# A change to a kernel

A Trainium2 kernel in raw Bass. Each change is traced through the code before it is run; then its result is given, and at the end why.

## The inputs

From the reference program:

~~~python
D_MODEL = 1024
BATCH = 1
SEQ = 512
DEPTH = 2
ATT_HEADS = 8
ATT_KV_HEADS = 2
HEAD_DIM = 64
IDX_HEADS = 8
IDX_DIM = 64
TOPK_MAX = 256
Q_BLOCK = 128
ROPE_THETA = 10000.0
RWKV_HEADS = 4
RWKV_HEAD = 64
RWKV_DECAY_LORA = 32
RWKV_A_LORA = 32
RWKV_MV_LORA = 32
RWKV_GATE_LORA = 64
RWKV_GN_EPS = 64e-5
GDN_HEADS = 4
GDN_HEAD = 64
GDN_CONV = 4
GDN_CHUNK = 64
D_FF = 2816
NORM_EPS = 1e-6
ATT_W = ATT_HEADS * HEAD_DIM
KV_W = ATT_KV_HEADS * HEAD_DIM
RWKV_W = RWKV_HEADS * RWKV_HEAD
GDN_W = GDN_HEADS * GDN_HEAD
MIX_W = ATT_W + RWKV_W + GDN_W
ATT_SPLITS = (ATT_W, KV_W, KV_W, IDX_HEADS * IDX_DIM, IDX_DIM, IDX_HEADS)
RWKV_SPLITS = (RWKV_W, RWKV_W, RWKV_W, RWKV_DECAY_LORA, RWKV_A_LORA, RWKV_GATE_LORA)
GDN_SPLITS = (GDN_W, GDN_W, GDN_W, GDN_W, GDN_HEADS, GDN_HEADS)
RWKV_IN = sum(RWKV_SPLITS)
GROUP_SPLITS = (sum(ATT_SPLITS), RWKV_IN, sum(GDN_SPLITS))
IN_W = sum(GROUP_SPLITS)
DEPTH_2 = 1
MEM_LEN = 256
EPS = 1e-6
FOX_HEADS = 8
FOX_HEAD_DIM = 64
TOP_K = 2
def setup_inputs(seed=0):
    out = dict(first_inputs(seed))
    for name, value in second_inputs(seed + 1).items():
        if name != "x":
            out[name + "_2"] = value
    return out
def setup_inputs(seed=0):
    import zlib
    import numpy as np
    out = dict(_drawn_inputs(seed))
    spreads = {}
    factors = {'att_q_norm': 7.054,
     'att_k_norm': 7.094,
     'rwkv_a0': 3.278,
     'rwkv_gn_w': 5.221,
     'rwkv_gn_b': 4.617,
     'rwkv_v0': 8.0,
     'rwkv_v_down': 7.445,
     'rwkv_v_up': 5.538,
     'gdn_o_norm': 4.659,
     'mem_norm_2': 8.0,
     'mix_norm_2': 4.607,
     'b_forget_2': 3.298,
     'w_alpha_up_2': 2.831,
     'b_alpha_2': 6.7,
     'fox_out_gain_2': 7.544,
     'gla_out_gain_2': 8.0,
     'cross_norm_2': 8.0,
     'moe_norm_2': 4.241,
     'b_router_group_2': 6.172,
     'b_router_expert_2': 28.024,
     'final_norm_2': 8.051}
    for name, (base, spread) in spreads.items():
        noise = np.random.default_rng([zlib.crc32(name.encode()), seed]).standard_normal(out[name].shape)
        drawn = base * np.exp(spread * noise) if base else spread * noise
        out[name] = jnp.asarray(drawn.astype(out[name].dtype))
    for name, factor in factors.items():
        out[name] = (out[name] * factor).astype(out[name].dtype)
    return out
~~~

## The kernel

This version passes the check below. Parts that the changes do not touch are left out, as marked.

~~~python
from contextlib import ExitStack
import concourse.bass as bass
from concourse import mybir
F32 = mybir.dt.float32
F32R = mybir.dt.float32r
U32 = mybir.dt.uint32
I32 = mybir.dt.int32
ALU = mybir.AluOpType
ACT = mybir.ActivationFunctionType
AX = mybir.AxisListType.X
P = 128
DEPTH, D, SEQ, D_FF = 2, 1024, 512, 2816
KC = D // P
NT = SEQ // P
# ... lines 15 to 26 left out
W_BUFS, LOOK, E_RING = 4, 3, 6
# ... lines 28 to 49 left out
    out, at = {}, 0
# ... lines 51 to 54 left out
CONST, NCONST = _columns([
    ("ident", P), ("ones", P), ("bones", P), ("rope", NT * 2 * HD), ("cmask", 4 * P), ("upper", P), ("lower", P),
    ("slower", P), ("supper", P), ("lev", 7 * P), ("levT", 7 * P), ("rank4", 4),
# ... lines 58 to 69 left out
    def step(self, *names):
        self.count += 1
        for name in names:
            assert name not in self.found, name
            self.found[name] = self.count
        return self.sem, 1
    def at(self, *name):
        return self.sem, 1 if self.value is None else self.value[name]
# ... lines 78 to 82 left out
    def wait_ge(self, *a, **k):
        return self
# ... lines 85 to 104 left out
def sweep(ap, n):
    return ap.unsqueeze(1).to_broadcast([P, n, ap.shape[-1]])
def two(ap):
    return ap.rearrange("p (c t) -> p c t", c=2)
def flat(ap):
    return ap.rearrange("p c t -> p (c t)")
# ... lines 111 to 118 left out
def build(nc, x_in, mem_in, const_in, w1_in, w2_in, y_out):
    with ExitStack() as ctx:
# ... lines 121 to 137 left out
        bank = [ctx.enter_context(nc.psum_tensor(f"bank{n}", [P, 512], F32)) for n in range(8)]
# ... lines 139 to 153 left out
        col = sb("col", 320)
# ... lines 155 to 169 left out
        def C(name, n=None):
            a, w = CONST[name]
            return const[:, a:a + w] if n is None else const[:, a + n * P:a + (n + 1) * P]
# ... lines 173 to 186 left out
        ident, ones, bones = C("ident"), C("ones"), C("bones")
# ... lines 188 to 206 left out
        for at, n, who in ((0, 17, pe), (17, 4, dve), (21, 2, dve), (23, 2, dve), (25, 1, pe)):
# ... lines 208 to 292 left out
        def mean_pe(e, tag, out):
            e.wait_ge(*pool.at("sum", tag, KC - 2))
            e.wait_ge(*act.at("square", tag, KC - 1))
            for t in range(NT):
                for n, part in enumerate((SUM, LAST)):
                    made = e.matmul(out[:, t:t + 1], part[:, t * P:(t + 1) * P], ones[:, 0:1], start=n == 0, stop=n == 1)
# ... lines 299 to 312 left out
        def norm_pe(e, tag, before=None):
            if before is not None:
                first = norm_order[tag][0]
                e.wait_ge(*dve.at("res", *before, first))
                for _ in range(2):
                    e.matmul(bank[first][:, :], ones, C("cmask"), start=True, stop=True)
# ... lines 319 to 474 left out
        def ffn_steps(key):
            for part, pairs in enumerate(FFN_PARTS):
                k, kd = part_slots(key, part)
                for i in range(3 * pairs):
                    gate = i // 2 if i < 2 * pairs and i % 2 else None
                    up = i // 2 - 1 if i and i <= 2 * pairs and i % 2 == 0 else None
                    more = k + i + 1 if i < 3 * pairs - 1 else part_slots(key, 1)[0] if part == 0 else None
                    yield (key, part), k, i, more, gate, up, i == 3 * pairs - 1
        def ffn_act(e, key, more_after):
            for unit, k, i, more, gate, up, end in ffn_steps(key):
                if more is None:
                    more = more_after
                if more is not None:
                    split_act(e, more)
# ... lines 489 to 495 left out
        def ffn_dve(e, key, more_after, nxt=None, gains=None):
            for unit, k, i, more, gate, up, end in ffn_steps(key):
# ... lines 498 to 500 left out
                if more is None:
                    more = more_after
                if more is not None:
                    split_dve(e, more)
# ... lines 505 to 538 left out
        def out_act(e, tag, k, count, more, done, ahead=0, begun=0):
# ... lines 540 to 549 left out
            if more is not None:
                split_act(e, more)
        def out_dve(e, tag, k, count, more, order, ahead=0, key=None, gains=None, ready=None, begun=0):
# ... lines 553 to 558 left out
            if more is not None:
                split_dve(e, more)
# ... lines 561 to 723 left out
        def inverse_dve(e, tag, R, B, part):
            for lv in range(1, 7):
                yield
                yield
                for i in range(2):
# ... lines 729 to 731 left out
                    e.copy_predicated(dst, sweep(C(mask, lv), 4).bitcast(U32), heads4(B[i][:, :])).then_inc(
# ... lines 733 to 737 left out
        def identities_pool(e, tag, R, part, ready):
            for wait in ready:
                e.wait_ge(*wait)
            for i in range(2):
                e.tensor_copy(R.T[:, i], sweep(ident, 4)).then_inc(*pool.step())
                e.tensor_copy(R.Tt[:, 2 * part + i], sweep(ident, 4)).then_inc(
# ... lines 744 to 882 left out
        def rwkv_room(l, A, S):
# ... lines 884 to 895 left out
            spilled = flat(xT)
            R.e_pos, R.e_neg, R.e_prev = (spilled[:, n * 2 * SEQ:(n + 1) * 2 * SEQ] for n in range(3))
            R.At, R.Bt, R.Kt, R.Rt = R.e_prev, flat(R.a_), R.e_neg, R.e_pos
            R.v_tok, R.b_tok, R.k_tok = (flat(x).rearrange("p (t n) -> p t n", t=NT) for x in (R.r_, R.k_, R.kk))
            free = flat(R.v_)
# ... lines 901 to 917 left out
        def masked(e, dst, b, mask, *name):
            for half in range(2):
                e.tensor_tensor(dst[:, 2 * half:2 * half + 2, :], pair(b[half]), sweep(mask, 2), ALU.mult).then_inc(
                    *dve.step(*([name] if half else [])))
        def first_level(e, dst, b, mask, *name):
            for half in range(2):
                e.copy_predicated(dst[:, 2 * half:2 * half + 2, :], sweep(mask, 2).bitcast(U32), pair(b[half])).then_inc(
# ... lines 925 to 927 left out
        def rwkv_pe(e, R):
# ... lines 929 to 966 left out
            for n, src in enumerate((flat(R.v_), R.Bt, R.Kt)):
# ... lines 968 to 1053 left out
        def rwkv_act(e, R):
# ... lines 1055 to 1088 left out
            e.activation(R.e_prev, R.e_prev, ACT.Exp).then_inc(*act.step(("e_prev", l)))
            e.activation(R.e_pos, R.cm, ACT.Exp).then_inc(*act.step(("e_pos", l)))
            e.activation(R.e_neg, R.cm, ACT.Exp, scale=-1.0).then_inc(*act.step(("e_neg", l)))
            e.activation(R.mid, R.mid, ACT.Exp).then_inc(*act.step(("mid", l)))
            e.activation(R.end, tiles(R.cm)[:, :, P - 1], ACT.Exp).then_inc(*act.step(("end", l)))
# ... lines 1094 to 1127 left out
        def rwkv_dve(e, R):
# ... lines 1129 to 1172 left out
            ldf = flat(R.ld)
            for n in range(8):
                e.tensor_tensor_scan(R.cm[:, n * P:(n + 1) * P], ones, ldf[:, n * P:(n + 1) * P], 0.0, ALU.mult,
# ... lines 1176 to 1185 left out
            af, kf, kkf, rf = flat(R.a_), flat(R.k_), flat(R.kk), flat(R.r_)
# ... lines 1187 to 1208 left out
            for part in range(2):
                for i in range(2):
# ... lines 1211 to 1214 left out
                    first_level(e, R.T[:, i], B, C("lev", 0), "T0", l, q)
                    yield
                    e.wait_ge(*pe.at("BA", l, q))
                    first_level(e, R.Tt[:, q], B, C("levT", 0), "start", tag, q)
# ... lines 1219 to 1221 left out
            for q in range(NT):
                for n, (mask, dst) in enumerate((("supper", R.AK), ("upper", R.RB), ("upper", R.RK))):
# ... lines 1224 to 1226 left out
                    masked(e, dst, B, C(mask), ("AK", "RB", "RK")[n], l, q)
# ... lines 1228 to 1269 left out
        def delta_room(l, A, S):
# ... lines 1271 to 1278 left out
            stat = col[:, 0:256].rearrange("p (n t h) -> p n t h", n=16, h=4)
            R.beta, R.g, R.gcum, R.egc, R.w_, R.x_, R.y4, R.nb, R.nbe, R.gl = (stat[:, n] for n in range(10))
            R.ea, R.stat = col[:, 256:260], col[:, 260:276]
            spilled = flat(xT)
            R.k_tok = spilled[:, 6 * SEQ:8 * SEQ].rearrange("p (t n) -> p t n", t=NT)
            R.vb = flat(R.v_).rearrange("p (t n) -> p t n", t=NT)
            projected = flat(xn)
# ... lines 1286 to 1295 left out
        def delta_pe(e, R):
            l, B, W = R.l, R.B, R.W
            tag = ("delta", l)
            qf, kf, vf = flat(R.q_), flat(R.k_), flat(R.v_)
# ... lines 1300 to 1308 left out
            e.matmul(B[0][:, 0:16], C("upper"), R.g, start=True, stop=True)
            e.matmul(B[0][:, 16:32], ones, R.g, start=True, stop=True).then_inc(*pe.step(("gc", l)))
# ... lines 1311 to 1324 left out
            for part in range(2):
                for i in range(2):
# ... lines 1327 to 1334 left out
                    for h in range(4):
                        made = e.matmul(R.D4[:, h * P:(h + 1) * P], R.g[:, q, h:h + 1].to_broadcast([P, P]), C("upper"),
# ... lines 1337 to 1360 left out
            for c in range(2):
                e.wait_ge(*dve.at("T", tag, 6, NT - 1))
                for q in range(NT):
                    for half in range(2):
                        h = 2 * half + c
                        made = e.matmul(B[c][half_of(half), q * P:(q + 1) * P],
                                        R.g[:, q, h:h + 1].to_broadcast([P, HD]), C("upper"), start=True, stop=True)
# ... lines 1368 to 1414 left out
        def delta_act(e, R):
# ... lines 1416 to 1430 left out
            e.activation(R.x_, R.x_, ACT.Exp).then_inc(*act.step())
            own(e, act)
            e.activation(R.x_, R.x_, ACT.Ln, bias=1.0).then_inc(*act.step())
            e.activation(R.ea, par1("a_log"), ACT.Exp).then_inc(*act.step(("softplus", l)))
# ... lines 1435 to 1437 left out
            e.activation(R.egc, R.gcum, ACT.Exp).then_inc(*act.step())
            e.activation(R.x_, R.x_, ACT.Exp).then_inc(*act.step())
            e.activation(R.gl, R.gl, ACT.Exp).then_inc(*act.step(("gl", l)))
# ... lines 1441 to 1450 left out
            for part in range(2):
                for i in range(2):
                    q = 2 * part + i
                    e.wait_ge(*dve.at("dec", l, q))
                    e.activation(R.dec, R.dec, ACT.Exp, scale=-1.0).then_inc(*act.step(("dec", l, q)))
# ... lines 1456 to 1466 left out
            for c in range(2):
                e.wait_ge(*pe.at("q_decay", l, c))
                e.activation(W[c], B[c][:, :], ACT.Exp).then_inc(*act.step(("q_decay", l, c)))
# ... lines 1470 to 1485 left out
        def delta_dve(e, R):
# ... lines 1487 to 1502 left out
            e.tensor_tensor(R.g, R.small[:, :, 12:16], sweep(par1("dt_bias"), NT), ALU.add).then_inc(*dve.step())
# ... lines 1504 to 1514 left out
            e.scalar_tensor_tensor(out=R.g, in0=R.w_, scalar=-1.0, in1=sweep(R.ea, NT), op0=ALU.mult,
# ... lines 1516 to 1519 left out
            e.tensor_copy(flat(R.gcum), B[0][:, 0:16]).then_inc(*dve.step())
            e.tensor_copy(flat(R.gl), B[0][:, 16:32]).then_inc(*dve.step())
# ... lines 1522 to 1539 left out
            for part in range(2):
                for i in range(2):
# ... lines 1542 to 1552 left out
                    e.tensor_tensor(R.dec, R.dec, sweep(C("lower"), 4), ALU.mult).then_inc(*dve.step())
# ... lines 1554 to 1570 left out
                    e.copy_predicated(R.T[:, i], sweep(C("lev", 0), 4).bitcast(U32), R.low).then_inc(*dve.step())
                    e.wait_ge(*act.at("Lt", l, q))
                    e.copy_predicated(R.Tt[:, q], sweep(C("levT", 0), 4).bitcast(U32), R.Lt[:, i]).then_inc(
# ... lines 1574 to 1617 left out
        def attention_room(l, A):
# ... lines 1619 to 1630 left out
            S.work = [S.late[:, 0:20 * HD], flat(mixed[:, 0:4, :])[:, 0:20 * HD]]
# ... lines 1632 to 1634 left out
            S.rope = C("rope").rearrange("p (t n) -> p t n", t=NT)
# ... lines 1636 to 1719 left out
        def attention_act(e, M, blocks, first, scale):
            tag, n = M.tag, len(blocks)
            for i in range(n + 2):
# ... lines 1723 to 1727 left out
                if i < n:
# ... lines 1729 to 1732 left out
                    if b.mask is None:
                        if g >= 2:
                            e.wait_ge(*pe.at("turn", tag, g - 2))
                        e.activation(p_row, M.SCORES[:, :b.width], ACT.Exp, bias=nm, scale=scale if b.scale is None else b.scale,
                                     accum_out=sm).then_inc(*act.step(("exp", tag, g), ("read", tag, g)))
                    else:
                        e.activation(p_row, p_row, ACT.Exp, bias=nm, scale=scale, accum_out=sm).then_inc(
# ... lines 1740 to 1801 left out
        def dsa_act(e, S):
# ... lines 1803 to 1813 left out
            e.activation(flat(S.stat), flat(S.stat), ACT.Sqrt, bias=eps[:, 0:1], scale=1.0 / HD).then_inc(
# ... lines 1815 to 1852 left out
        def dsa_pool(e, S):
            l = S.l
            for t in range(NT):
# ... lines 1856 to 1862 left out
                e.tensor_tensor(w3[:, :, 0:32], S.heads[:, t, :, 32:64], sweep(sin[:, 0:32], 20), ALU.mult).then_inc(
                    *pool.step())
                e.tensor_tensor(w3[:, :, 32:64], S.heads[:, t, :, 0:32], sweep(sin[:, 32:64], 20), ALU.mult).then_inc(
# ... lines 1866 to 1869 left out
        def dsa_dve(e, S):
# ... lines 1871 to 1877 left out
            e.reciprocal(flat(S.stat), flat(S.stat)).then_inc(*dve.step())
# ... lines 1879 to 1886 left out
            for t in range(NT):
# ... lines 1888 to 1893 left out
                e.tensor_tensor(S.o3, S.heads[:, t], sweep(S.rope[:, t, 0:HD], 20), ALU.mult).then_inc(*dve.step())
# ... lines 1895 to 1902 left out
            for q in range(NT):
                w = P * (q + 1)
                mask = C("cmask")[:, 4 * P - w:4 * P]
                keep, score, spare = S.keeps[q % 2][:, 0:w], S.score[:, :w], S.spare[:, :w]
                if q > 0:
# ... lines 1908 to 1931 left out
                    e.tensor_scalar(keep, score, S.thr, None, ALU.is_gt).then_inc(*dve.step())
# ... lines 1933 to 1939 left out
                    e.tensor_tensor_scan(spare, ones[:, 0:1].to_broadcast([P, w]), score, 0.0, ALU.mult,
# ... lines 1941 to 1978 left out
        def gla_room(F):
# ... lines 1980 to 1991 left out
            G.end, G.stat = col[:, 0:8], col2[:, 24:28]
# ... lines 1993 to 2085 left out
        def second_dve(e, F, G, N):
# ... lines 2087 to 2090 left out
            for n in range(4):
                e.wait_ge(*act.at("in2", G_GLA + n))
                e.tensor_scalar(G.gate[:, n, :], G.gate[:, n, :], par2("gla_gain")[:, n:n + 1], None, ALU.mult).then_inc(
                    *dve.step(*([("gates",)] if n == 3 else [])))
# ... lines 2095 to 2097 left out
        def tile_unit_pe(e, tag, q, wrk, heads, sums, stat, b, free):
# ... lines 2099 to 2102 left out
            for c in range(4):
                made = e.matmul(sums[:, n * c:n * c + n], wrk[:, c * P:(c + 1) * P], bones[:, 0:P:HD] if n == 2 else
                                ones[:, 0:1], start=True, stop=True)
# ... lines 2106 to 2142 left out
        def log_sigmoid_act(e, tag, s1):
            e.wait_ge(*dve.at("minus_abs", tag))
            e.activation(s1, s1, ACT.Exp).then_inc(*act.step())
            own(e, act)
            e.activation(s1, s1, ACT.Ln, bias=1.0).then_inc(*act.step(("log", tag)))
        def fox_blocks(F):
            blocks = []
            for q in range(NT):
                w = P * (q + 1)
                for h in range(8):
                    part = slice(HD * (h % 2), HD * (h % 2) + HD)
                    blocks.append(Block(
                        w, [(F.q_[part, h // 2, q * P:(q + 1) * P], F.k_[part, h // 2, 0:w]),
                            (ident[:, h:h + 1].to_broadcast([P, P]), F.cf[:, 0:w])],
                        C("cmask")[:, 4 * P - w:4 * P], lambda s, c=h // 2: F.v[:, s, c * P:(c + 1) * P], part,
# ... lines 2158 to 2187 left out
        def fox_dve(e, F):
# ... lines 2189 to 2192 left out
            e.tensor_tensor_scan(s1, ones[0:8, 0:1].to_broadcast([8, SEQ]), cf, 0.0, ALU.mult, ALU.add).then_inc(
# ... lines 2194 to 2279 left out
        def gla_act(e, G):
# ... lines 2281 to 2285 left out
            e.activation(G.ek, G.ek, ACT.Exp).then_inc(*act.step())
            e.activation(G.end, G.end, ACT.Exp).then_inc(*act.step(("to_end",)))
# ... lines 2288 to 2295 left out
            for lv in range(7):
                late, early = split_view(G.eq, lv)[:, :, 1, :], split_view(G.ek, lv)[:, :, 0, :]
                e.wait_ge(*dve.at("gap", lv, 0))
                e.activation(late, late, ACT.Exp).then_inc(*act.step(("gap", lv, 0)))
                e.wait_ge(*dve.at("gap", lv, 1))
                e.activation(early, early, ACT.Exp).then_inc(*act.step(("gap", lv, 1)))
# ... lines 2302 to 2305 left out
            e.activation(G.eq, G.cs, ACT.Exp).then_inc(*act.step(("q_decay",)))
# ... lines 2307 to 2316 left out
        def gla_dve(e, G):
# ... lines 2318 to 2326 left out
            for n in range(8):
                e.tensor_tensor_scan(cs[:, n * P:(n + 1) * P], ones, la[:, n * P:(n + 1) * P], 0.0, ALU.mult,
# ... lines 2329 to 2343 left out
            for q in range(NT):
                for half in range(2):
                    dst, src = pair_of(q, half)
                    e.wait_ge(*pe.at("pair", -1, q, half))
                    e.tensor_tensor(dst, src, sweep(ident, 2), ALU.mult).then_inc(*dve.step(("pair", -1, q, half)))
# ... lines 2349 to 2352 left out
            for lv in range(7):
# ... lines 2354 to 2371 left out
                mask = sweep(C("levT", lv), 2).bitcast(U32)
# ... lines 2373 to 2406 left out
        def memory_pe(e):
            for c in range(KC):
                e.wait_ge(*act.at("mem_sq", c))
                e.matmul(bank[4][:, :MEM], ones, tmp[2][:, c % 2 * MEM:(c % 2 + 1) * MEM], start=c == 0,
# ... lines 2411 to 2437 left out
                                           in1=rstd, op0=ALU.mult, op1=ALU.mult).then_inc(
                        *dve.step(*([("mem_normed",)] if c == KC - 1 else [])))
                yield
        def cross_room(F):
            X, A = Room(), Arena(4 * SLOT)
            X.k_, X.v = F.k_mem, F.v_mem
            X.q_ = A.take(4 * SEQ).rearrange("p (c t) -> p c t", c=4)
            X.plus, X.minus = col2[:, 100:104], col2[:, 104:108]
            X.attend = [softmax_room(("cross", n), A, banks, at) for n, banks, at in (
                (0, bank[5:8], 0), (1, bank[1:4], 8))]
            return X
        def cross_blocks(X, n):
            blocks = []
            for q in range(NT):
                for h in (n, n + 2):
                    b = Block(
                        MEM, [(X.q_[:, h, q * P:(q + 1) * P], X.k_[:, h, :])], None,
                        lambda s, h=h: X.v[:, s, h * P:(h + 1) * P], slice(0, P), mixed[:, h, q * P:(q + 1) * P])
                    b.scale, b.minus = X.plus[:, q:q + 1], X.minus[:, q:q + 1]
                    blocks.append(b)
            return blocks
        def cross_pe(e, X):
            gate_first_pe(e, "cross", XQ_AT, 0)
            gate_up_pe(e, XQ_AT + 1, 2, None)
            weave(*((1, attention_pe(e, X.attend[n], cross_blocks(X, n), 0, [act.at("cross_q", 3)])) for n in range(2)))
        def later(split, e, k):
            for _ in range(8):
                yield
            split(e, k)
        def cross_act(e, X):
            rows_act_in(e, "cross", par2("cross_norm"), [
                [dve.at("res", "mix2_out", 0, c)] + ([pe.at("down", ("mix2_out", 0), 7)] if c >= 6 else [])
                for c in range(KC)])
            split_act(e, XQ_AT + 1)
            root_act(e, "cross", side_of("cross"))
            for n in range(4):
                e.wait_ge(*pe.at("used", XQ_AT + n // 2))
                e.activation(X.q_[:, n, :], bank[n][:, :], ACT.Copy).then_inc(*act.step(("cross_q", n)))
                if n == 1:
                    split_act(e, XO_AT)
            weave(*((1, attention_act(e, X.attend[n], cross_blocks(X, n), 0, P ** -0.5)) for n in range(2)),
                  (1, later(split_act, e, XO_AT + 1)))
        def cross_dve(e, X):
            split_dve(e, XQ_AT + 1)
            root_dve(e, "cross")
            own(e, dve)
            e.tensor_scalar(X.plus, rstd_col, P ** -0.5, None, ALU.mult).then_inc(*dve.step())
            e.tensor_scalar(X.minus, rstd_col, -P ** -0.5, None, ALU.mult).then_inc(*dve.step())
            split_dve(e, XO_AT)
            weave(*((1, attention_dve(e, X.attend[n], cross_blocks(X, n), 0, P ** -0.5)) for n in range(2)),
                  (1, later(split_dve, e, XO_AT + 1)))
        ids_row, ids_slot = ids[:, 0:8], ids[:, 8:15]
        token_rows = flat(mixed).rearrange("p (t d) -> p t d", t=NT)
        picked = tmp[0][:, 0:128].rearrange("p (k t n) -> p k t n", k=2, t=NT)
        chosen = tmp[1][:, 0:64].rearrange("p (t n) -> p t n", t=NT)
        gate_of = col2[:, 0:8].rearrange("p (k t) -> p k t", k=2)
        moe_rows = [xn[:, (c + 4) % KC, :] for c in range(KC)]
        turned_banks = [1, 2, 3, 4, 5, 6]
        lev_at = CONST["lev"][0]
        x_tok = [C("rope"), C("cmask"), const[:, lev_at:lev_at + 512], const[:, lev_at + 512:lev_at + 1024],
                 v_first[:, 0:512], v_first[:, 512:1024], tmp[2][:, :], tmp[3][:, :]]
        def turned_bank(t, half):
            return bank[turned_banks[(2 * t + half) % len(turned_banks)]]
        def router_pe(e):
            k = ROUTER_AT
            w = columns(k)
            e.wait_ge(*there(k))
            for i, c in enumerate(norm_order["moe"]):
                e.wait_ge(*act.at("moe_row", c))
                if i == KC - 1:
                    mean_pe(e, "moe", bank[7])
                for t in range(NT):
                    made = e.matmul(bank[0][:, 20 * t:20 * t + 20], moe_rows[c][:, t * P:(t + 1) * P], w[:, c, 0:20],
                                    start=i == 0 and t == 0, stop=i == KC - 1 and t == NT - 1)
            made.then_inc(*pe.step(("logits",), ("slot", k)))
            for t in range(NT):
                for half in range(2):
                    b, before = turned_bank(t, half), 2 * t + half - len(turned_banks)
                    if before >= 0:
                        e.wait_ge(*act.at("token_rows", before // 2, before % 2))
# ... lines 2518 to 2523 stand in the diff
                            act.at("x_tok", before - 2 * NT)))
# ... lines 2525 to 2539 stand in the diff
                if c >= 6:
                    e.wait_ge(*pe.at("down", ("cross_out", 0), KC - 1))
                e.activation(moe_rows[c], xT[:, c, :], ACT.Copy, scale=par2("moe_norm")[:, c:c + 1]).then_inc(
                    *act.step(("moe_row", c)))
                square_act(e, "moe", i, None)
            root_act(e, "moe", bank[7])
            for t in range(NT):
                for half in range(2):
                    e.wait_ge(*pe.at("token_rows", t, half))
                    if t == 0 and half == 0:
# ... lines 2550 to 2563 stand in the diff
            e.wait_ge(*pe.at("logits"))
            own(e, dve)
            e.tensor_tensor(logits, bank[0][:, 0:80].rearrange("p (t n) -> p t n", t=NT), wide(rstd_col, [P, NT, 20]),
                            ALU.mult).then_inc(*dve.step())
            own(e, dve)
            e.tensor_tensor(logits, logits, sweep(par2("b_router"), NT), ALU.add).then_inc(*dve.step())
            ex, oh, es, o1, o2, w_ = (col[:, 96 + 16 * n:112 + 16 * n].rearrange("p (t n) -> p t n", t=NT)
                                      for n in range(6))
            mx, pg, p1, p2 = (col[:, 80 + 4 * n:84 + 4 * n] for n in range(4))
            big = col[:, 192:256].rearrange("p (t e n) -> p t e n", t=NT, e=4)
            rank = sweep(C("rank4"), NT)
            def over(ap):
                return wide(ap, [P, NT, 4])
            def first_of(dst, src, top):
                own(e, dve)
                e.tensor_tensor(dst, src, over(top), ALU.is_equal).then_inc(*dve.step())
                own(e, dve)
                e.tensor_tensor(dst, dst, rank, ALU.mult).then_inc(*dve.step())
                own(e, dve)
                e.tensor_reduce(mx, dst, AX, ALU.max).then_inc(*dve.step())
                own(e, dve)
                e.tensor_tensor(dst, dst, over(mx), ALU.is_equal).then_inc(*dve.step())
            own(e, dve)
            e.tensor_reduce(pg, logits[:, :, 0:4], AX, ALU.max).then_inc(*dve.step())
            first_of(oh, logits[:, :, 0:4], pg)
            own(e, dve)
            e.tensor_tensor(big, logits[:, :, 4:20].rearrange("p t (g n) -> p t n g", g=4),
                            oh.unsqueeze(2).to_broadcast([P, NT, 4, 4]), ALU.mult).then_inc(*dve.step())
            own(e, dve)
            e.tensor_reduce(flat(es), big.rearrange("p t e n -> p (t e) n"), AX, ALU.add).then_inc(*dve.step())
            own(e, dve)
            e.tensor_reduce(p1, es, AX, ALU.max).then_inc(*dve.step())
            first_of(o1, es, p1)
            own(e, dve)
            e.scalar_tensor_tensor(out=w_, in0=o1, scalar=NEG, in1=es, op0=ALU.mult, op1=ALU.add).then_inc(*dve.step())
            own(e, dve)
            e.tensor_reduce(p2, w_, AX, ALU.max).then_inc(*dve.step())
            first_of(o2, w_, p2)
            own(e, dve)
            for k, one in enumerate((o1, o2)):
                e.tensor_tensor(picked[:, k].rearrange("p t (g n) -> p t g n", g=4),
                                oh.unsqueeze(3).to_broadcast([P, NT, 4, 4]),
                                one.unsqueeze(2).to_broadcast([P, NT, 4, 4]), ALU.mult).then_inc(*dve.step())
            own(e, dve)
            e.tensor_tensor(chosen, picked[:, 0], picked[:, 1], ALU.add).then_inc(*dve.step(("chosen",)))
            e.tensor_tensor(ex, logits[:, :, 0:4], over(pg), ALU.subtract).then_inc(*dve.step())
            e.tensor_tensor(col[:, 112:116], p2, p1, ALU.subtract).then_inc(*dve.step(("gaps",)))
# ... lines 2611 to 2620 stand in the diff
            own(e, dve)
            e.tensor_tensor(base, ends, more, ALU.subtract).then_inc(*dve.step())
            own(e, dve)
# ... lines 2624 to 2630 stand in the diff
            own(e, dve)
            e.tensor_tensor(place, place, ranks, ALU.add).then_inc(*dve.step())
            own(e, dve)
            e.scalar_tensor_tensor(out=place, in0=sweep(C("expert"), NT), scalar=float(P), in1=place, op0=ALU.mult,
                                   op1=ALU.add).then_inc(*dve.step())
            own(e, dve)
            for k in range(2):
                e.tensor_tensor(picked[:, k], picked[:, k], place, ALU.mult).then_inc(*dve.step())
            own(e, dve)
            e.tensor_reduce(col[:, 264:272], picked.rearrange("p k t n -> p (k t) n"), AX, ALU.add).then_inc(*dve.step())
            own(e, dve)
            e.tensor_copy(ids_row, col[:, 264:272]).then_inc(*dve.step(("rows",)))
            seven = col[:, 192:192 + MORE * 16].rearrange("p (j n) -> p j n", j=MORE)
            own(e, dve)
            e.tensor_tensor(seven, sweep(ends, MORE), wide(C("expert")[:, 0:MORE], [P, MORE, 16]), ALU.is_le).then_inc(
                *dve.step())
            own(e, dve)
            e.tensor_reduce(col2[:, 64:71], seven, AX, ALU.add).then_inc(*dve.step())
            own(e, dve)
            e.tensor_scalar(col2[:, 64:71], col2[:, 64:71], float(N_EXPERTS - 1), 6.0, ALU.min, ALU.mult).then_inc(
                *dve.step())
            own(e, dve)
            e.tensor_scalar(col2[:, 64:71], col2[:, 64:71], float(EXPERT_AT), None, ALU.add).then_inc(*dve.step())
            own(e, dve)
            e.tensor_copy(ids_slot, col2[:, 64:71]).then_inc(*dve.step(("slots",)))
            for n in range(LOOK):
                split_expert_dve(e, n)
            second = col[:, 112:116]
            e.wait_ge(*act.at("gates"))
            e.tensor_reduce(mx, ex, AX, ALU.add).then_inc(*dve.step())
            e.tensor_scalar(p1, second, 1.0, None, ALU.add).then_inc(*dve.step())
            own(e, dve)
            e.tensor_tensor(mx, mx, p1, ALU.mult).then_inc(*dve.step())
            own(e, dve)
            e.reciprocal(gate_of[:, 0], mx).then_inc(*dve.step())
            own(e, dve)
            e.tensor_tensor(gate_of[:, 1], gate_of[:, 0], second, ALU.mult).then_inc(*dve.step())
        flat_xn, flat_mixed = flat(xn), flat(mixed)
        rows_in, rows_out = ([flat_xn[:, (2 * m + n) * D:(2 * m + n + 1) * D] for n in range(2)] for m in range(2))
        row_hi, row_lo = ([over(f"row_{n}{i}", mixed_at + 4 * (2 * m + i) * D, D) for i in range(2)]
                          for m, n in enumerate(("hi", "lo")))
        e_hi, e_lo = ([over(f"e_{n}{i}", arena_at + 4 * (W_BUFS * m + i) * SLOT, SLOT) for i in range(W_BUFS)]
                      for m, n in enumerate(("hi", "lo")))
        spare_at = 2 * W_BUFS * SLOT
        e_ring = [arena[:, spare_at + n * SLOT:spare_at + (n + 1) * SLOT] for n in range(E_RING - RING)] + [
            ring[:, k % RING, :] for k in range(len(sources) - RING, len(sources))]
        turn_at = spare_at + (E_RING - RING) * SLOT
        h_hi2, h_lo2 = ([over(f"h_{n}{i}", arena_at + 4 * (turn_at + (2 * m + i) * 512), 512) for i in range(2)]
                        for m, n in enumerate(("turned_hi", "turned_lo")))
        h_full = [arena[:, turn_at + (4 + n) * 512:turn_at + (5 + n) * 512] for n in range(2)]
        assert turn_at + 6 * 512 <= ARENA
        GATE, UP, TURNED_H, Y, ROWS = bank[0], bank[1], bank[2], bank[3:5], bank[5:7]
        pieces = [(0, s) for s in range(4)]
        for b in range(1, BLOCKS):
            pieces += [(b, s) for s in range(4)] + [(b - 1, 4), (b - 1, 5)]
        pieces += [(BLOCKS - 1, 4), (BLOCKS - 1, 5)]
        place_of = {piece: m for m, piece in enumerate(pieces)}
        def low_done(m):
            return (pool if pieces[m][1] == 5 else dve).at("expert_lo", m)
        def split_expert_act(e, m):
            e.wait_ge(expert_landed[m % E_RING], 16 * (m // E_RING + 1))
            if m >= W_BUFS:
                e.wait_ge(*pe.at("expert_used", m - W_BUFS))
            e.activation(e_hi[m % W_BUFS][:, :], e_ring[m % E_RING], ACT.Copy).then_inc(*act.step(("expert_hi", m)))
        def split_expert_dve(e, m):
            if pieces[m][1] != 5:
                e.wait_ge(*act.at("expert_hi", m))
                e.tensor_tensor(e_lo[m % W_BUFS][:, :], e_ring[m % E_RING], e_hi[m % W_BUFS][:, :].bitcast(F32),
                                ALU.subtract).then_inc(*dve.step(("expert_lo", m)))
        def split_expert_pool(e, m):
            e.wait_ge(*act.at("expert_hi", m))
            e.tensor_tensor(e_lo[m % W_BUFS][:, :], e_ring[m % E_RING], e_hi[m % W_BUFS][:, :].bitcast(F32),
                            ALU.subtract).then_inc(*pool.step(("expert_lo", m)))
        def piece_pe(e, m, left, out, start, stop):
            e.wait_ge(*low_done(m))
            for k in range(2):
                for part, w in ((0, e_hi), (0, e_lo), (1, e_hi)):
                    for half in range(2):
                        made = e.matmul(out[half][:, :], left[part](k),
                                        w[m % W_BUFS][:, k * D + half * 512:k * D + half * 512 + 512],
                                        start=start and k == 0 and part == 0 and w is e_hi,
                                        stop=stop and k == 1 and part == 1)
            made.then_inc(*pe.step(("expert_used", m)))
        def turn_rows_pe(e, b):
            e.wait_ge(rows_landed[b % 2], 16 * (b // 2 + 1))
            for c in range(KC):
                if b and c % 4 == 0:
                    e.wait_ge(*dve.at("row_lo", b - 1, c // 4))
                made = e.transpose(ROWS[c // 4][:, c % 4 * P:(c % 4 + 1) * P], rows_in[b % 2][:, c * P:(c + 1) * P],
                                   ident)
                if c % 4 == 3:
                    made.then_inc(*pe.step(("row_turn", b, c // 4)))
        def turn_h_pe(e, b):
            e.wait_ge(*dve.at("expert_h", b))
            if b:
                e.wait_ge(*dve.at("h_lo", b - 1))
            for f in range(4):
                made = e.transpose(TURNED_H[:, f * P:(f + 1) * P], h_full[b % 2][:, f * P:(f + 1) * P], ident)
            made.then_inc(*pe.step(("h_turn", b)))
        def down_expert_pe(e, b, s):
            if s == 4:
                e.wait_ge(*dve.at("h_lo", b))
                if b:
                    e.wait_ge(*act.at("expert_y", b - 1))
                    e.wait_ge(*dve.at("expert_y", b - 1))
            piece_pe(e, place_of[b, s], [lambda k, x=x: x[b % 2][:, (2 * (s - 4) + k) * P:(2 * (s - 4) + k + 1) * P]
                                         for x in (h_hi2, h_lo2)], Y, s == 4, s == 5)
        def experts_pe(e):
            turn_rows_pe(e, 0)
            for b in range(BLOCKS):
                for s in range(4):
                    if s == 0:
                        e.wait_ge(*dve.at("row_lo", b, 1))
                        if b:
                            e.wait_ge(*dve.at("expert_h", b - 1))
                    piece_pe(e, place_of[b, s], [lambda k, x=x: x[b % 2][:, (2 * s + k) * P:(2 * s + k + 1) * P]
                                                 for x in (row_hi, row_lo)], (GATE, UP), s == 0, s == 3)
                    if s == 1 and b:
                        turn_h_pe(e, b - 1)
                if b + 1 < BLOCKS:
                    turn_rows_pe(e, b + 1)
                if b:
                    for s in (4, 5):
                        down_expert_pe(e, b - 1, s)
            turn_h_pe(e, BLOCKS - 1)
            for s in (4, 5):
                down_expert_pe(e, BLOCKS - 1, s)
        def rows_act(e, b):
            for half in range(2):
                e.wait_ge(*pe.at("row_turn", b, half))
                if b >= 2:
                    e.wait_ge(*pe.at("expert_used", place_of[b - 2, 3]))
                e.activation(row_hi[b % 2][:, 512 * half:512 * half + 512], ROWS[half][:, :], ACT.Copy).then_inc(
                    *act.step(("row_hi", b, half)))
        def rows_dve(e, b):
            for half in range(2):
                part = slice(512 * half, 512 * half + 512)
                e.wait_ge(*act.at("row_hi", b, half))
                e.tensor_tensor(row_lo[b % 2][:, part], ROWS[half][:, :], row_hi[b % 2][:, part].bitcast(F32),
                                ALU.subtract).then_inc(*dve.step(("row_lo", b, half)))
        def turned_h_act(e, b):
            e.wait_ge(*pe.at("h_turn", b))
            if b >= 2:
                e.wait_ge(*pe.at("expert_used", place_of[b - 2, 5]))
            e.activation(h_hi2[b % 2][:, :], TURNED_H[:, :], ACT.Copy).then_inc(*act.step(("h_hi", b)))
        def turned_h_dve(e, b):
            e.wait_ge(*act.at("h_hi", b))
            e.tensor_tensor(h_lo2[b % 2][:, :], TURNED_H[:, :], h_hi2[b % 2][:, :].bitcast(F32), ALU.subtract).then_inc(
                *dve.step(("h_lo", b)))
        def silu_act(e, b):
            e.wait_ge(*pe.at("expert_used", place_of[b, 3]))
            if b >= 2:
                e.wait_ge(*pe.at("h_turn", b - 2))
            e.activation(h_full[b % 2], GATE[:, :], ACT.Silu).then_inc(*act.step(("expert_silu", b)))
        def silu_dve(e, b):
            e.wait_ge(*act.at("expert_silu", b))
            e.tensor_tensor(h_full[b % 2], h_full[b % 2], UP[:, :], ALU.mult).then_inc(*dve.step(("expert_h", b)))
        def out_rows(e, b):
            e.wait_ge(*pe.at("expert_used", place_of[b, 5]))
            if b >= 2:
                e.wait_ge(rows_stored[b % 2], 16 * (b // 2))
        def experts_act(e):
            rows_act(e, 0)
            for m, (b, s) in enumerate(pieces):
                if m + LOOK < len(pieces):
                    split_expert_act(e, m + LOOK)
                if s == 1 and b:
                    turned_h_act(e, b - 1)
# ... lines 2799 to 2807 left out
        def experts_dve(e):
            rows_dve(e, 0)
            for m, (b, s) in enumerate(pieces):
                if m + LOOK < len(pieces):
                    split_expert_dve(e, m + LOOK)
# ... lines 2813 to 2845 left out
        def experts_sync(e):
# ... lines 2847 to 2858 left out
            for m, (b, s) in enumerate(pieces):
# ... lines 2860 to 2879 left out
                while stored < BLOCKS and m >= place_of[stored, 5] + E_RING + LOOK:
# ... lines 2881 to 2909 left out
        def end_dve(e):
            for s in range(NT + 2):
                if s < NT:
                    first, second = back[s]
                    e.wait_ge(rows_back[s], 32)
                    for half in range(2):
                        cols = slice(512 * half, 512 * half + 512)
                        e.scalar_tensor_tensor(out=first[:, cols], in0=first[:, cols], scalar=gate_of[:, 0, s:s + 1],
                                               in1=x_tok[2 * s + half], op0=ALU.mult, op1=ALU.add).then_inc(*dve.step())
# ... lines 2919 to 2937 left out
        R, D_, S, N = [], [], [], []
# ... lines 2939 to 3068 left out
def layout(inputs):
# ... lines 3070 to 3079 left out
        out, at = [], 0
# ... lines 3081 to 3157 left out
    both = np.stack([gate, up], 4).transpose(0, 1, 3, 2, 4, 5).reshape(N_EXPERTS, 4, P, SLOT)
# ... lines 3159 to 3168 left out
    const = np.concatenate([np.eye(P), np.ones((P, P)), (r // HD) == (s // HD), rope, cmask, r <= s, r >= s, r > s,
# ... lines 3170 to 3187 left out
~~~

## The check

Each version is built for the chip and then run in the instruction-level simulator with its race detector on. The run must end, and the outputs must be finite and agree with the reference within bounds. A version can fail by a data race, a semaphore race, a deadlock, NaN or inf, wrong values, a read of memory that it has not written, or a refusal by the build. The simulator fills memory that was never written with NaN and refuses most reads of bytes that still belong to an earlier tile.

## Change 1, to the kernel above

~~~diff
--- before.py
+++ after.py
@@ -2518,6 +2518,14 @@
                     for n in range(4):
                         made = e.transpose(b[:, n * P:(n + 1) * P], moe_rows[4 * half + n][:, t * P:(t + 1) * P], ident)
                     made.then_inc(*pe.step(("token_rows", t, half)))
+            e.wait_ge(*dve.at("chosen"))
+            e.matmul(bank[7][:, 0:64], C("supper"), flat(chosen), start=True, stop=False)
+            for t in range(NT - 1):
+                e.matmul(bank[7][:, 16 * (t + 1):64], ones, sweep(chosen[:, t, :], NT - 1 - t), start=False,
+                         stop=t == NT - 2)
+            for t in range(NT):
+                made = e.matmul(bank[0][:, 0:16], ones, chosen[:, t, :], start=t == 0, stop=t == NT - 1)
+            made.then_inc(*pe.step(("ranks",)))
             for n in range(2 * NT):
                 b, before = turned_bank(NT, n), 2 * NT + n - len(turned_banks)
                 e.wait_ge(*(act.at("token_rows", before // 2, before % 2) if before < 2 * NT else
@@ -2525,15 +2533,6 @@
                 for m in range(4):
                     made = e.transpose(b[:, m * P:(m + 1) * P], xT[:, 4 * (n % 2) + m, n // 2 * P:(n // 2 + 1) * P], ident)
                 made.then_inc(*pe.step(("x_tok", n)))
-            e.wait_ge(*dve.at("chosen"))
-            e.wait_ge(*act.at("x_tok", 2 * NT - 1))
-            e.matmul(bank[3][:, 0:64], C("supper"), flat(chosen), start=True, stop=False)
-            for t in range(NT - 1):
-                e.matmul(bank[3][:, 16 * (t + 1):64], ones, sweep(chosen[:, t, :], NT - 1 - t), start=False,
-                         stop=t == NT - 2)
-            for t in range(NT):
-                made = e.matmul(bank[4][:, 0:16], ones, chosen[:, t, :], start=t == 0, stop=t == NT - 1)
-            made.then_inc(*pe.step(("ranks",)))
         def router_act(e):
             for i, c in enumerate(norm_order["moe"]):
                 e.wait_ge(*dve.at("res", "cross_out", 0, c))
@@ -2550,14 +2549,14 @@
                         e.wait_ge(*dve.at("rstd", "moe"))
                     e.activation(token_rows[:, t, 512 * half:512 * half + 512], turned_bank(t, half)[:, :], ACT.Copy,
                                  scale=rstd_col[:, t:t + 1]).then_inc(*act.step(("token_rows", t, half)))
+            for n in range(LOOK):
+                split_expert_act(e, n)
+            e.wait_ge(*dve.at("gaps"))
+            e.activation(col[:, 96:116], col[:, 96:116], ACT.Exp).then_inc(*act.step(("gates",)))
             e.wait_ge(rows_zeroed, 16 * BLOCKS)
             for n in range(2 * NT):
                 e.wait_ge(*pe.at("x_tok", n))
                 e.activation(x_tok[n], turned_bank(NT, n)[:, :], ACT.Copy).then_inc(*act.step(("x_tok", n)))
-            for n in range(LOOK):
-                split_expert_act(e, n)
-            e.wait_ge(*dve.at("gaps"))
-            e.activation(col[:, 96:116], col[:, 96:116], ACT.Exp).then_inc(*act.step(("gates",)))
         def router_dve(e):
             root_dve(e, "moe")
             logits = col[:, 0:80].rearrange("p (t n) -> p t n", t=NT)
@@ -2611,10 +2610,10 @@
             more, ends, base = (col2[:, 16 + 16 * n:32 + 16 * n] for n in range(3))
             place = col[:, 192:256].rearrange("p (t n) -> p t n", t=NT)
             e.wait_ge(*pe.at("ranks"))
-            e.tensor_scalar(more, bank[4][:, 0:16], P + 0.5, None, ALU.is_gt).then_inc(*dve.step())
+            e.tensor_scalar(more, bank[0][:, 0:16], P + 0.5, None, ALU.is_gt).then_inc(*dve.step())
             for n in (2, 3):
                 own(e, dve)
-                e.scalar_tensor_tensor(out=more, in0=bank[4][:, 0:16], scalar=n * P + 0.5, in1=more, op0=ALU.is_gt,
+                e.scalar_tensor_tensor(out=more, in0=bank[0][:, 0:16], scalar=n * P + 0.5, in1=more, op0=ALU.is_gt,
                                        op1=ALU.add).then_inc(*dve.step())
             own(e, dve)
             e.tensor_tensor_scan(ends, ones[:, 0:16], more, 0.0, ALU.mult, ALU.add).then_inc(*dve.step())
@@ -2624,7 +2623,7 @@
             e.tensor_tensor(base, base, C("expert"), ALU.subtract).then_inc(*dve.step())
             own(e, dve)
             e.tensor_scalar(base, base, float(P), float(P * (N_EXPERTS - 1)), ALU.mult, ALU.add).then_inc(*dve.step())
-            ranks = bank[3][:, 0:64].rearrange("p (t n) -> p t n", t=NT)
+            ranks = bank[7][:, 0:64].rearrange("p (t n) -> p t n", t=NT)
             e.tensor_scalar(place, ranks, P - 0.5, None, ALU.is_gt).then_inc(*dve.step())
             own(e, dve)
             e.tensor_tensor(place, place, sweep(base, NT), ALU.mult).then_inc(*dve.step())
~~~

### Trace

1. The diff in order.
- PE: the `ranks` matmuls move ahead of the `x_tok` transposes. Destinations change from bank[3] columns 0:64 and bank[4] columns 0:16 to bank[7] and bank[0].
- PE: the old block goes, with its waits on `dve.at("chosen")` (kept at the new place) and `act.at("x_tok", 2 * NT - 1)` (kept nowhere).
- ACT: `split_expert_act` for n = 0..2 and the `gates` Exp on `col[:, 96:116]` move ahead of the `rows_zeroed` wait and the eight `x_tok` copies.
- DVE: `more` is made from bank[0], and `ranks` is read from bank[7].

2. Is bank[7] free when the new matmul starts? `mean_pe(e, "moe", bank[7])` wrote columns 0..3 and `root_act(e, "moe", bank[7])` reads them. `chosen` comes after `root_dve` on DVE, and the logits multiply uses `rstd_col`. The interior of the root pair is left out, but the statistic must pass from ACT to DVE before `chosen`. PE waits for `chosen`, so the ACT read is ordered first.

3. Is bank[0] free? The logits are read once, by `e.tensor_tensor(logits, bank[0][:, 0:80]...)`. `own(e, dve)` follows, and `chosen` is many steps later. The PE wait on `chosen` closes it.

4. Flags in bank[7]: the first matmul has `start=True` over 0:64, then t = 0 writes 16:64, t = 1 writes 32:64, t = 2 writes 48:64 with stop. The Trainium skill's PSUM page says a first matmul clears the bits of its whole bank and later ones add where the bit is set. Columns 16:64 had their bits set by the first, so the additions are right. In bank[0], t = 0 starts and t = 1..3 accumulate over 16 columns. The groups sit in separate banks. Widths match: 48 = 3 x 16, 32, 16.

5. Operands: `C("supper")` and `ones` are stationary, `chosen` lies in tmp[1][:, 0:64]. Copies into `x_tok` overwrite rope, cmask, and 1024 columns from `lev_at`, that is lev (896) and 128 of levT; supper precedes lev in the table. tmp[2] and tmp[3] are not tmp[1]. The values are intact.

6. Does the move create a cycle? PE waits for `chosen`, which needs `logits` (issued earlier on PE) and the moe root (before `token_rows` on ACT). ACT's `token_rows` copies need only `token_rows` transposes issued before the ranks. ACT then waits for `expert_landed[0..2]`, whose loads are in left-out lines; the router slot is released at `("slot", k)`, already on PE before. `gaps` follows `chosen` on DVE with no wait between. The printed lines show no cycle.

7. Does the early Exp disturb DVE? It rewrites 96:116. After `gaps`, DVE uses `place` at 192:256, 264:272, and `seven` from 192. The second read of 96:116 is after `e.wait_ge(*act.at("gates"))`. `oh` at 112:128 is last read for `picked`, before `chosen`. Nothing conflicts.

8. Does the early `split_expert_act` disturb anything? It writes e_hi[0..2] in the arena. The earlier arena users printed, such as `X.q_`, are cross operands, finished before the residual that ACT waited for. The source of the zeroing DMA is not printed, so whether it lies there cannot be told; the wait still stands ahead of the copies into `x_tok`.

9. DVE reads bank[0] and bank[7] for ranks. The next writer of bank[0] is GATE in `piece_pe` for (0, 0), after `e.wait_ge(*dve.at("row_lo", 0, 1))`, which is later on DVE than all of `router_dve`. Ordered. No printed expert block writes bank[7].

10. The removed wait: what else did `act.at("x_tok", 7)` order? Banks by hand, with `turned_banks` index (8 + n) % 6:
- n = 0: bank[3]; n = 1: bank[4]; n = 2: bank[5]; n = 3: bank[6].
- n = 4: bank[1]; n = 5: bank[2]; n = 6: bank[3]; n = 7: bank[4].
PE waits inside the loop use before = 2 + n. For n = 0..5 that is `token_rows` 2..7. For n = 6 it is `x_tok` 0, for n = 7 `x_tok` 1. PE thus leaves the router having waited on ACT only up to copy 1. The ACT reads of bank[5] (n = 2) and bank[6] (n = 3) are not waited for there.

11. Who next writes bank[5] and bank[6]? `ROWS` is `bank[5:7]`, and `experts_pe` opens with `turn_rows_pe(e, 0)`. For b = 0 its only printed wait is `e.wait_ge(rows_landed[0], 16)`; the `row_lo` wait is under `if b and ...`. It transposes into ROWS[0] = bank[5] for c = 0..3 and ROWS[1] = bank[6] for c = 4..7.

12. Does `rows_landed[0]` carry the order instead? The rows need the row indices (`rows` on DVE) and the `token_rows` data in `mixed`. `rows` needs `pe.at("ranks")`. Before, that came after ACT's `x_tok` 7, so both the direct PE wait and the index chain covered bank[5]. Now `ranks` precedes every `x_tok` transpose, and `token_rows` precedes the copies on ACT. DVE's waits on ACT before `rows` name nothing later than the root. Neither `rows` nor `token_rows` implies copy 2.

13. Could another ACT wait cover it? `expert_hi` 0..2 and `gates` now precede the copies on ACT, so they give nothing. `row_hi(0, 0)` is after the copies but itself waits for `row_turn(0, 0)`, so it is too late. The DMA issuing lines (2847 to 2858) and the stage assembly (2939 on) are left out; a wait on `x_tok` there would close it, but none is printed.

14. Is it a real conflict? The reader is ACT and the writer TensorE, on the same bank and quadrants. The PSUM page of the Trainium skill says such accesses are not arbitrated and must be guarded by semaphore; different engines run apart. ACT may be held at `rows_zeroed` before copy 0, though PE cannot pass n = 6 until copy 0 is read. Copies 2 and 3 remain unordered against the first row transposes. The other expert banks are safe: UP (bank[1]) waits for `row_lo(0, 1)`, which follows `row_hi(0, 1)` and so all copies; TURNED_H and Y come later still.

15. Weighing. Bank choice, flags, operands and the Exp move hold, and no cycle shows. The one fault found is the lost order between ACT's `x_tok` 2 and 3 reads of bank[5] and bank[6] and PE's `turn_rows_pe(e, 0)`. The forecast is a data race on PSUM, reduced in confidence by the unseen DMA waits, which might carry the order.

Verdict before the run: it fails with a data race (chance of passing: 33 in 100).

### Result

The version failed with a data race.

~~~text
PsumBankConflict: PSUM bank conflict (core 0): PE WRITE(bank5) and the earlier Activation READ(bank5) both use PSUM bank 5, partitions 0-31, and nothing orders them: the earlier instruction is Activation instruction #1533 and engine PE is only synchronized with Activation instructions through #1532.
Prior Instruction I-21837 : ACT Activation wait:S[matmuls_done]>=1419 out=[dt.float32@const_set+1920:[[3732, 128], [1, 512]]] in=[dt.float32@bank5_set:[[512, 128], [1, 512]], 0, 1, 0] func=ActivationFunctionType.Copy  update:S[activations_done]++1
Current Instruction I-16191 :  PE Matmult wait:S[rows0_landed]>=16 out=[dt.float32@bank5_set:[[512, 128], [1, 128]]] in=[dt.float32@const_set:[[3732, 128], [1, 128]], dt.float32@xn_set:[[4096, 128], [1, 128]]] start_tensor_calc=True stop_tensor_calc=True is_transpose=True tile_size=(128, 128) tile_position=(0, 0) 
~~~

## Trying a fix

Steps 10 to 12 found this. Offset `const_set+1920` is `lev_at`, so Activation #1533 is copy `x_tok` 2 out of bank5. PE knows ACT through #1532, copy 1, and its transpose waits only for `rows0_landed`. Bank[6] with copy 3 is the same slip.

~~~diff
--- before.py
+++ after.py
@@ -2736,4 +2736,5 @@
                                          for x in (h_hi2, h_lo2)], Y, s == 4, s == 5)
         def experts_pe(e):
+            e.wait_ge(*act.at("x_tok", 2 * NT - 1))
             turn_rows_pe(e, 0)
             for b in range(BLOCKS):
~~~

The new wait puts all eight ACT copies ahead of the first transpose into bank[5] and bank[6], while the ranks stay early. PE has issued every `x_tok` transpose by then, and the copies need nothing from the expert stage, so no cycle shows. The load for `rows0_landed` had already completed without a reported race. What remains is a hidden conflict in left-out DMA lines, such as reuse of a buffer once guarded through `ranks`. Chance of passing: 87 in 100.

The patched version passed the check.

The run bears out the cause: with this one wait added, the version passes (not run on a chip). The wait cures the race but over-orders: `x_tok` 3 would cover both banks, so overlap with copies 4 to 7 is given up. "the copies need nothing from the expert stage" is false: in ACT's queue they follow `split_expert_act` for n = 0..2, which waits for `expert_landed`. The remark on the load rests on left-out lines.

## Why change 1 failed

The deciding rule is that TensorE and ScalarE accesses to one PSUM bank and quadrant must be ordered by a semaphore; it is in the Trainium skill's PSUM page. Before the change, PE's wait for `x_tok` 7 ahead of `ranks` covered the row transposes directly, and the row indices through `ranks`. By that page a chip would be harmed where the two overlap: a collision error and wrong data read. Not run on a chip.

The trace in hindsight. The forecast was right. Steps 10 to 12 decided it. Step 6 is false in "need only `token_rows` transposes": the first copy also waits for `dve.at("rstd", "moe")`. That DVE step precedes `chosen`, so no cycle follows. The message settles the doubt in step 13 for bank 5: no wait in the left-out lines closes that pair. The second pair, copy 3 on bank 6, is not named by the message; the patched version orders it by the same wait. Steps 2, 6, 8, 9, 12 and 13 leaned on left-out lines.

To carry over. When a block moves earlier and a wait goes with it, list every later access that the wait ordered, on that engine's queue and on engines that it signals, to the PSUM banks and SBUF bytes whose earlier accesses the wait covered. Then test whether any remaining wait, on a DMA semaphore or another, still implies those earlier accesses.
